# Final combine phase: residual additions of three prompt tiles moved from the vector engine to GpSimd, with new semaphores and re-counted waits

A Trainium2 kernel in raw Bass, reviewed for correctness before it was run.

## The reference

~~~python
import jax, jax.numpy as jnp
from jax import lax
import numpy as np
D_MODEL = 1024
BATCH = 1
SEQ = 1024
DEPTH = 1
DEC_BATCH = 1
DEC_SEQ = 32
PAST_LEN = 1024
CHUNK = 64
D_MIX = D_MODEL
RET_HEADS = 4
RET_DK = 128
RET_DV = 128
HG_HEADS = 4
HG_DK = 128
HG_DV = 128
RET_QK = RET_HEADS * RET_DK
RET_W = RET_HEADS * RET_DV
HG_QK = HG_HEADS * HG_DK
HG_W = HG_HEADS * HG_DV
IN_SIZES = (RET_QK, RET_QK, RET_W, RET_W, HG_QK, HG_QK, HG_W, HG_W)
D_IN = RET_QK * 2 + RET_W * 2 + HG_QK * 2 + HG_W * 2
N_GROUPS = 4
EXP_PER_GROUP = 4
N_EXPERTS = N_GROUPS * EXP_PER_GROUP
TOP_K = 2
D_EXPERT = 512
ROPE_BASE = 10000.0
EPS = 1e-6
kernel_name = "hymba_retention_hgrn2_hmoe_stream_step"
def rmsnorm(x, g):
    xf = x.astype(jnp.float32)
    y = xf * lax.rsqrt(jnp.mean(xf * xf, axis=-1, keepdims=True) + EPS)
    return (y * g.astype(jnp.float32)).astype(x.dtype)
def head_rmsnorm(o, g):
    H, dv = o.shape[2], o.shape[3]
    y = o * lax.rsqrt(jnp.mean(o * o, axis=-1, keepdims=True) + EPS)
    return y * g.astype(jnp.float32).reshape(H, dv)
def rotary(x, pos):
    half = x.shape[-1] // 2
    inv = 1.0 / (ROPE_BASE ** (jnp.arange(half, dtype=jnp.float32) / half))
    ang = pos.astype(jnp.float32)[:, None] * inv[None, :]
    cos = jnp.cos(ang)[None, :, None, :]
    sin = jnp.sin(ang)[None, :, None, :]
    x1 = x[..., :half].astype(jnp.float32)
    x2 = x[..., half:].astype(jnp.float32)
    return jnp.concatenate([x1 * cos - x2 * sin, x2 * cos + x1 * sin], axis=-1)
def retention_log_decay():
    return jnp.log(1.0 - jnp.exp2(-5.0 - jnp.arange(RET_HEADS, dtype=jnp.float32)))
def retention_chunk(S, q, k, v):
    L = q.shape[1]
    lg = retention_log_decay()
    j = jnp.arange(L, dtype=jnp.float32)
    diff = j[:, None] - j[None, :]
    D = jnp.where(diff[None] >= 0, jnp.exp(jnp.maximum(diff, 0.0)[None] * lg[:, None, None]), 0.0)
    A = jnp.einsum('blhk,bmhk->bhlm', q, k) * D[None]
    intra = jnp.einsum('bhlm,bmhv->blhv', A, v)
    inter_dec = jnp.exp((j[:, None] + 1.0) * lg[None, :])
    inter = jnp.einsum('blhk,bhkv->blhv', q, S) * inter_dec[None, :, :, None]
    k_dec = k * jnp.exp((L - 1.0 - j)[:, None] * lg[None, :])[None, :, :, None]
    S_new = jnp.exp(L * lg)[None, :, None, None] * S + jnp.einsum('blhk,blhv->bhkv', k_dec, v)
    return S_new, intra + inter
def hgrn2_chunk(S, q, k, v, logf):
    L = q.shape[1]
    b = jnp.cumsum(logf, axis=1)
    inter = jnp.einsum('blhk,bhkv->blhv', q * jnp.exp(b), S)
    causal = jnp.tril(jnp.ones((L, L), dtype=bool))
    diff = b[:, :, None] - b[:, None, :]
    dec = jnp.exp(jnp.where(causal[None, :, :, None, None], diff, -jnp.inf))
    A = jnp.einsum('blhk,bmhk,blmhk->bhlm', q, k, dec)
    intra = jnp.einsum('bhlm,bmhv->blhv', A, v)
    bl = b[:, -1]
    k_dec = k * jnp.exp(bl[:, None] - b)
    S_new = jnp.exp(bl)[..., None] * S + jnp.einsum('blhk,blhv->bhkv', k_dec, v)
    return S_new, intra + inter
def run_chunks(step, S0, seqs):
    T = seqs[0].shape[1]
    S0 = S0.astype(jnp.float32)
    if T <= CHUNK:
        return step(S0, *seqs)
    nc = T // CHUNK
    def to_chunks(a):
        return jnp.moveaxis(a.reshape((a.shape[0], nc, CHUNK) + a.shape[2:]), 1, 0)
    S, ys = lax.scan(lambda S, xs: step(S, *xs), S0, tuple(to_chunks(a) for a in seqs))
    ys = jnp.moveaxis(ys, 0, 1)
    return S, ys.reshape((ys.shape[0], T) + ys.shape[3:])
def split_cols(a, sizes):
    out, start = [], 0
    for s in sizes:
        out.append(a[..., start:start + s])
        start += s
    return out
def token_mixer(h, s_ret, s_hg, pos, W_in, ret_norm_g, hg_norm_g, lb, W_out):
    B, T, _ = h.shape
    proj = h @ W_in
    rq, rk, rv, rg, hq, hf, hi, hgt = split_cols(proj, IN_SIZES)
    q_r = rotary(rq.reshape(B, T, RET_HEADS, RET_DK), pos)
    k_r = rotary(rk.reshape(B, T, RET_HEADS, RET_DK), pos) * (RET_DK ** -0.5)
    v_r = rv.reshape(B, T, RET_HEADS, RET_DV)
    s_ret_new, o_r = run_chunks(retention_chunk, s_ret, (q_r, k_r, v_r))
    o_r = head_rmsnorm(o_r, ret_norm_g).reshape(B, T, RET_W) * jax.nn.silu(rg.astype(jnp.float32))
    z = hf.astype(jnp.float32)
    lb = lb.astype(jnp.float32)
    logf = jnp.log(lb + (1.0 - lb) * jax.nn.sigmoid(z)).reshape(B, T, HG_HEADS, HG_DK)
    k_h = ((1.0 - lb) * jax.nn.sigmoid(-z)).reshape(B, T, HG_HEADS, HG_DK)
    q_h = hq.reshape(B, T, HG_HEADS, HG_DK) * (HG_DK ** -0.5)
    v_h = hi.reshape(B, T, HG_HEADS, HG_DV)
    s_hg_new, o_h = run_chunks(hgrn2_chunk, s_hg, (q_h, k_h, v_h, logf))
    o_h = head_rmsnorm(o_h, hg_norm_g).reshape(B, T, HG_W) * jax.nn.silu(hgt.astype(jnp.float32))
    o = jnp.concatenate([o_r, o_h], axis=-1).astype(h.dtype)
    return o @ W_out, s_ret_new, s_hg_new
def hier_moe(h, W_rg, b_rg, W_re, b_re, W_gate_e, W_up_e, W_down_e):
    B, T, D = h.shape
    xt = h.reshape(B * T, D)
    pg = jax.nn.softmax((xt @ W_rg + b_rg).astype(jnp.float32), axis=-1)
    g_w, g_idx = lax.top_k(pg, 1)
    g_w, g_idx = g_w[:, 0], g_idx[:, 0]
    el = (xt @ W_re + b_re).astype(jnp.float32).reshape(-1, N_GROUPS, EXP_PER_GROUP)
    el_sel = jnp.einsum('ng,nge->ne', jax.nn.one_hot(g_idx, N_GROUPS, dtype=jnp.float32), el)
    pe = jax.nn.softmax(el_sel, axis=-1)
    e_w, e_loc = lax.top_k(pe, TOP_K)
    e_w = e_w / jnp.sum(e_w, axis=-1, keepdims=True)
    w = g_w[:, None] * e_w
    e_idx = g_idx[:, None] * EXP_PER_GROUP + e_loc
    combine = jnp.sum(jax.nn.one_hot(e_idx, N_EXPERTS, dtype=jnp.float32) * w[..., None], axis=1)
    combine = combine.astype(xt.dtype)
    y = jnp.zeros_like(xt)
    for e in range(N_EXPERTS):
        hid = jax.nn.silu(xt @ W_gate_e[e]) * (xt @ W_up_e[e])
        y = y + combine[:, e:e + 1] * (hid @ W_down_e[e])
    return y.reshape(B, T, D)
def trunk(x, c, s_ret, s_hg, pos, W_ada, b_ada, norm1_g, norm2_g, W_in, ret_norm_g, hgrn_norm_g,
          hgrn_lb_logits, W_out, W_router_group, b_router_group, W_router_expert, b_router_expert,
          W_gate_e, W_up_e, W_down_e, final_norm_g):
    lb_all = jnp.cumsum(jax.nn.softmax(hgrn_lb_logits.astype(jnp.float32), axis=0), axis=0)
    new_r, new_h = [], []
    for l in range(DEPTH):
        mod = jax.nn.silu(c) @ W_ada[l] + b_ada[l]
        sh1, sc1, gt1, sh2, sc2, gt2 = jnp.split(mod[:, None, :], 6, axis=-1)
        h = rmsnorm(x, norm1_g[l]) * (1 + sc1) + sh1
        mix, sr, shg = token_mixer(h, s_ret[l], s_hg[l], pos, W_in[l], ret_norm_g[l], hgrn_norm_g[l],
                                   lb_all[l], W_out[l])
        x = x + (gt1 * mix).astype(x.dtype)
        h = rmsnorm(x, norm2_g[l]) * (1 + sc2) + sh2
        ff = hier_moe(h, W_router_group[l], b_router_group[l], W_router_expert[l], b_router_expert[l],
                      W_gate_e[l], W_up_e[l], W_down_e[l])
        x = x + (gt2 * ff).astype(x.dtype)
        new_r.append(sr)
        new_h.append(shg)
    return rmsnorm(x, final_norm_g), jnp.stack(new_r), jnp.stack(new_h)
def setup_inputs(seed: int = 0) -> dict:
    key = jax.random.key(seed)
    ks = jax.random.split(key, 24)
    f32 = jnp.float32
    D = D_MODEL
    n = lambda k, shape, s: jax.random.normal(k, shape, f32) * s
    return {
        'x_prompt': n(ks[0], (BATCH, SEQ, D), 1.0),
        'x_sample': n(ks[1], (DEC_BATCH, DEC_SEQ, D), 1.0),
        'c_prompt': n(ks[2], (BATCH, D), 1.0),
        'c_sample': n(ks[3], (DEC_BATCH, D), 1.0),
        'state_ret': n(ks[4], (DEPTH, DEC_BATCH, RET_HEADS, RET_DK, RET_DV), 1.0),
        'state_hgrn': n(ks[5], (DEPTH, DEC_BATCH, HG_HEADS, HG_DK, HG_DV), 1.0),
        'W_ada': n(ks[6], (DEPTH, D, 6 * D), 0.5 * D ** -0.5),
        'b_ada': n(ks[7], (DEPTH, 6 * D), 0.02),
        'norm1_g': 1.0 + n(ks[8], (DEPTH, D), 0.02),
        'norm2_g': 1.0 + n(ks[9], (DEPTH, D), 0.02),
        'W_in': n(ks[10], (DEPTH, D, D_IN), D ** -0.5),
        'ret_norm_g': 1.0 + n(ks[11], (DEPTH, RET_W), 0.02),
        'hgrn_norm_g': 1.0 + n(ks[12], (DEPTH, HG_W), 0.02),
        'hgrn_lb_logits': n(ks[13], (DEPTH + 1, HG_QK), 0.5),
        'W_out': n(ks[14], (DEPTH, D_MIX, D), D_MIX ** -0.5),
        'W_router_group': n(ks[15], (DEPTH, D, N_GROUPS), D ** -0.5),
        'b_router_group': n(ks[16], (DEPTH, N_GROUPS), 0.01),
        'W_router_expert': n(ks[17], (DEPTH, D, N_EXPERTS), D ** -0.5),
        'b_router_expert': n(ks[18], (DEPTH, N_EXPERTS), 0.01),
        'W_gate_e': n(ks[19], (DEPTH, N_EXPERTS, D, D_EXPERT), D ** -0.5),
        'W_up_e': n(ks[20], (DEPTH, N_EXPERTS, D, D_EXPERT), D ** -0.5),
        'W_down_e': n(ks[21], (DEPTH, N_EXPERTS, D_EXPERT, D), D_EXPERT ** -0.5),
        'final_norm_g': 1.0 + n(ks[22], (D,), 0.02),
    }
def reference(x_prompt, x_sample, c_prompt, c_sample, state_ret, state_hgrn, W_ada, b_ada, norm1_g,
              norm2_g, W_in, ret_norm_g, hgrn_norm_g, hgrn_lb_logits, W_out, W_router_group,
              b_router_group, W_router_expert, b_router_expert, W_gate_e, W_up_e, W_down_e,
              final_norm_g):
    Bp, Tp, _ = x_prompt.shape
    Ts = x_sample.shape[1]
    s_ret0 = jnp.zeros((DEPTH, Bp, RET_HEADS, RET_DK, RET_DV), jnp.float32)
    s_hg0 = jnp.zeros((DEPTH, Bp, HG_HEADS, HG_DK, HG_DV), jnp.float32)
    pos_p = jnp.arange(Tp, dtype=jnp.int32)
    y_prompt, state_ret_prompt, state_hgrn_prompt = trunk(
        x_prompt, c_prompt, s_ret0, s_hg0, pos_p, W_ada, b_ada, norm1_g, norm2_g, W_in, ret_norm_g,
        hgrn_norm_g, hgrn_lb_logits, W_out, W_router_group, b_router_group, W_router_expert,
        b_router_expert, W_gate_e, W_up_e, W_down_e, final_norm_g)
    pos_s = PAST_LEN + jnp.arange(Ts, dtype=jnp.int32)
    y_sample, state_ret_sample, state_hgrn_sample = trunk(
        x_sample, c_sample, state_ret, state_hgrn, pos_s, W_ada, b_ada, norm1_g, norm2_g, W_in,
        ret_norm_g, hgrn_norm_g, hgrn_lb_logits, W_out, W_router_group, b_router_group,
        W_router_expert, b_router_expert, W_gate_e, W_up_e, W_down_e, final_norm_g)
    return (y_prompt, y_sample, state_ret_prompt, state_hgrn_prompt, state_ret_sample, state_hgrn_sample)
_drawn_inputs = setup_inputs
def setup_inputs(seed=0):
    import zlib
    import numpy as np
    out = dict(_drawn_inputs(seed))
    spreads = {}
    factors = {'norm1_g': 2.866,
     'norm2_g': 5.837,
     'ret_norm_g': 8.0,
     'hgrn_norm_g': 8.0,
     'b_router_group': 8.0,
     'b_router_expert': 27.949,
     'final_norm_g': 7.836}
    for name, (base, spread) in spreads.items():
        noise = np.random.default_rng([zlib.crc32(name.encode()), seed]).standard_normal(out[name].shape)
        drawn = base * np.exp(spread * noise) if base else spread * noise
        out[name] = __import__('jax').numpy.asarray(drawn.astype(out[name].dtype))
    for name, factor in factors.items():
        out[name] = (out[name] * factor).astype(out[name].dtype)
    return out
~~~

## The kernel before

This version passed the check below.

Parts that the change does not touch are left out, as marked.

~~~python
from contextlib import ExitStack
import numpy as np
import concourse.bass as bass
from concourse import mybir
F32 = mybir.dt.float32
F32R = mybir.dt.float32r
I32 = mybir.dt.int32
ALU = mybir.AluOpType
ACT = mybir.ActivationFunctionType
AX = mybir.AxisListType.X
P = 128
D = 1024
KD = D // P
SEQ = 1024
DEC = 32
PAST = 1024
NTOK = SEQ + DEC
NP_T = SEQ // P
NT = NP_T + 1
HEADS = 4
D_IN = 4096
EPS = 1e-6
N_GROUPS = 4
PER_GROUP = 4
NE = N_GROUPS * PER_GROUP
F = 512
KF = F // P
CHUNKS = 12
RAW = 6
EARLY = 0
SET_OF = (0, 1, 2, 3, 3, 3, 4, 4, 4)
GROUPS = ((0, 2), (2, 4), (4, 7), (7, NT))
W_OUT_AT = (4, 5, 0, 1, 2, 3, 4, 5)
UNIT_AT = (2560, 1536, 3584, 2048, 0, 512, 1024, 3072)
SLOTS = 2 * NTOK
ROWS = SLOTS + NT * P
PIECE = NTOK // 3
SCALE = float(np.float32(128.0) ** np.float32(-0.5))
LEVELS = (64, 32, 16, 8, 4, 2, 1)
SMALL = 5
REST = DEC
COLS = 1 + (NTOK - P) // REST
PRIMED = 4
KEPT = dict(ident=P, ones=P, tri=P, iota=NE, limits=COLS - 1, place=NE, token=NT)
TABLES = dict(cos=NT * 64, sin=NT * 64, ret_decay=HEADS * P, q_decay=HEADS * P, level_mask=(SMALL + 1) * 32, own_block=P,
              k_decay=2 * HEADS, s_decay=2 * HEADS)
CONSTS = {**KEPT, **TABLES}
N_KEPT, N_TABLES = sum(KEPT.values()), sum(TABLES.values())
AT = {name: at for part in (KEPT, TABLES) for name, at in zip(part, np.cumsum([0, *part.values()]).tolist())}
# ... lines 50 to 84 left out
def allocate(nc, ctx, phase):
    def sb(name, shape, dt=F32):
        return ctx.enter_context(nc.sbuf_tensor(f"{phase}_{name}", shape, dt))
    def ps(name, shape):
        return ctx.enter_context(nc.psum_tensor(f"{phase}_{name}", shape, F32))
    def sem(name):
        return ctx.enter_context(nc.semaphore(f"{phase}_{name}"))
# ... lines 92 to 96 left out
def phase_condition(nc, s):
    with ExitStack() as ctx:
        sb, ps, sem = allocate(nc, ctx, "condition")
        XB, LB = 5, 2
# ... lines 101 to 112 left out
        ps_ada = [ps(f"ps_ada{n}", [P, 512]) for n in range(2)]
        of_tile = lambda t: t.rearrange("p (k l) -> p k l", l=P)
        ps_x = [ps(f"ps_x{n}", [P, 4, P]) for n in range(2)] + [of_tile(t) for t in s.ps_p]
        bank = [s.ps_p[0], s.ps_p[1], s.ps_d.rearrange("p c l -> p (c l)")]
# ... lines 117 to 130 left out
        LUMPS = (0, 2, 1, 3)
        tile_at = lambda p: p - 1 if p else NT - 1
        rows_of = lambda p: xt[:, (p - 1) % XB, :] if p else x_dec[:, :]
        @block.sync
        def _(sp):
# ... lines 136 to 289 left out
        def _(dve):
# ... lines 291 to 335 left out
            def sample(g):
# ... lines 337 to 339 left out
                dve.wait_ge(xhigh, NT)
                part = s.h_sample[:, k:k + 4, :]
                dve.tensor_tensor(part, h32[:, k:k + 4, SEQ:NTOK], gain[:, k:k + 4, 1:2].broadcast_to([P, 4, DEC]),
                                  ALU.mult).then_inc(h_done, 1)
                dve.wait_ge(h_done, 4 * g + 1)
                dve.tensor_tensor(part, part, mod_col[:, k:k + 4, 1:2].broadcast_to([P, 4, DEC]), ALU.add)\
                   .then_inc(h_done, 1)
            def shifted(k):
# ... lines 348 to 385 left out
def phase_mixers(nc, s):
    R = HEADS
    with ExitStack() as ctx:
        sb, ps, sem = allocate(nc, ctx, "mixers")
        raw = s.raw.rearrange("p u (k n) -> p u k n", k=KD)
        w_hi, w_lo = s.w_hi, s.w_lo
        high_of = lambda u: s.w0_hi[:, :, :] if u in (0, 3) else w_hi[:, :, u % 4, :]
        low_of = lambda u: s.w0_lo[:, :, :] if u in (0, 3) else w_lo[:, :, u % 4, :]
        log_f = sb("log_f", [P, NTOK])
        hk = sb("hk", [P, NTOK])
        hq = sb("hq", [P, NTOK])
        gate = sb("gate", [P, 2, NTOK])
        span = sb("span", [P, 8, P])
        decay = sb("decay", [P, 9, P])
# ... lines 400 to 462 left out
        pieces = [slice(n * PIECE, (n + 1) * PIECE) for n in range(3)]
        tile_at = lambda i: i - 1 if i else NT - 1
        at = lambda i: tile_at(i) * P
        frames = lambda i: width(tile_at(i))
        def counts(e, g):
            n = {m: e.snap(g * m + PRIMED) for m in (1, 2, 8, 9, 12, 16, 32, 36, 64, 80)}
# ... lines 469 to 471 left out
        def _(sp):
            w_in = a["W_in"][0].rearrange("(k p) n -> p k n", p=P)
            w_ada = a["W_ada"][0].rearrange("(k p) n -> p k n", p=P)
            def load(g, u):
# ... lines 476 to 499 left out
                if u == 4:
                    if not isinstance(g, int):
                        sp.wait_ge(ss_stored, sp.snap(g * 32 + PRIMED))
                        carry(sp, idle)
# ... lines 504 to 516 left out
            def sample_states(g):
                val = lambda v: v if isinstance(v, int) else sp.snap(v)
                head, made = val(g * 1), val(g * 9 + (1 + PRIMED))
                sp.wait_ge(s_done, made)
                if not isinstance(g, int):
                    carry(sp, idle)
                for c, name in enumerate(("ret", "hgrn")):
                    sp.dma_start(s.outs[f"state_{name}_sample"][0, 0, bass.ds(head, 1)].rearrange("h k v -> k h v"),
                                 s_sa[:, c:c + 1, :]).then_inc(ss_stored, 16)
            def late_stores(g):
                val = lambda v: v if isinstance(v, int) else sp.snap(v)
                head, after, added = val(g * 1), val(g * 9 + (9 + PRIMED)), val(g * 1 + (1 + PRIMED))
                sp.wait_ge(ada_read, added)
                if not isinstance(g, int):
                    carry(sp, idle)
                row = s.mod_scr.rearrange("s (r b q n) -> s r q b n", r=R, b=2, q=4)
# ... lines 533 to 535 left out
                sp.wait_ge(s_done, after)
                if not isinstance(g, int):
                    carry(sp, idle)
                for c, name in enumerate(("ret", "hgrn")):
                    sp.dma_start(s.outs[f"state_{name}_prompt"][0, 0, bass.ds(head, 1)].rearrange("h k v -> k h v"),
                                 s_pr[:, c:c + 1, :]).then_inc(sp_stored, 16)
                sp.wait_ge(out_done, after)
                if not isinstance(g, int):
                    carry(sp, idle)
                dst = s.o_scr.rearrange("(c g p) t -> g p c t", c=2, g=HEADS)
# ... lines 546 to 568 left out
        def _(pool):
# ... lines 570 to 575 left out
            with pool.Fori(0, R) as g:
                n = counts(pool, g)
                def refine(i):
                    w = frames(i)
                    b = i % 2
                    step = lambda m: n[36] + (4 * i + m)
                    m, y = mean_sq[0:w, b, :], norm[0:w, b, 0, :]
                    t = [norm[0:w, b, c, :] for c in range(4)]
# ... lines 584 to 612 left out
        def _(act):
            def split(u, raws, before):
                act.wait_ge(raw_in[u % 4], raws + 16 * (u // 4 + 1))
                if before is not None:
                    act.wait_ge(*before)
                act.activation(high_of(u), raw[:, u % 4], ACT.Copy).then_inc(hi_done, 1)
            with act.Fori(0, R) as g:
# ... lines 620 to 626 left out
                def read_block(j, parts=(0, 1, 2)):
                    for c in parts:
# ... lines 629 to 636 left out
                        elif j < 3:
                            if j == 1 and c == 0:
                                act.wait_ge(out_done, n[9])
                            last = act.activation(gate[:, j - 1, some_frames], src, ACT.Silu)
                        else:
                            last = act.activation(hq[:, some_frames], src, ACT.Copy, scale=SCALE)
# ... lines 643 to 667 left out
                def squares_of(i):
# ... lines 669 to 679 left out
                    act.activation(mean_sq[0:w, b, :], mean_sq[0:w, b, :], ACT.Identity, bias=s.eps[0:w, :])\
                       .then_inc(seed_done, 1)
                def normalise(i):
                    w, b = frames(i), i % 2
                    act.wait_ge(norm_step, n[36] + 4 * (i + 1))
# ... lines 685 to 729 left out
                for i in range(NT + 2):
# ... lines 731 to 744 left out
                    if i >= 2:
                        normalise(i - 2)
                    if i >= 3:
                        store(i - 3)
# ... lines 749 to 762 left out
        def _(pe):
            def turned_piece(j, c, units, free):
                if c == 0:
                    pe.wait_ge(lo_done, units)
                if free is not None:
                    pe.wait_ge(*free)
                some_frames = pieces[c]
# ... lines 770 to 777 left out
            for g in range(R):
# ... lines 779 to 806 left out
                def scores(i):
# ... lines 808 to 817 left out
                    pe.wait_ge(ahc_done, n[8] + max(i - 1, 0))
                    block = lambda j: slice(32 * j, 32 * j + 32)
                    if w == P:
                        for j in range(2):
# ... lines 822 to 906 left out
        def _(dve):
# ... lines 908 to 911 left out
            with dve.Fori(0, R) as g:
                n = counts(dve, g)
                def split_next(u):
                    with dve.If(g < R - 1):
                        split(u, n[8] + 8)
                bound_at = lambda c: s.bound[:, c, bass.ds(n["round"], 1)]
                dve.wait_ge(kdec_done, n[9])
                col = dve.snap(g * 2 + AT["k_decay"])
# ... lines 920 to 978 left out
                def gated(i):
# ... lines 980 to 990 left out
                    for c in range(2):
                        col = dve.snap(g * 1 + (32 + 4 * c))
                        last = dve.scalar_tensor_tensor(
                            out=o_out[:, b, c, 0:w], in0=ps_ot[:, c, 0:w], scalar=s.cols[:, bass.ds(col, 1)],
                            in1=gate[:, c, at(i):at(i) + w], op0=ALU.mult, op1=ALU.mult)
                    last.then_inc(out_done, 1)
                def scored(i):
# ... lines 998 to 1021 left out
                def rotary(i):
# ... lines 1023 to 1031 left out
                    if i:
                        dve.wait_ge(kdec_done, n[9] + i)
                    pair = lambda t, half: t[0:w].rearrange("p (c a) d -> p c a d", a=2)[:, :, half, :]
                    dve.tensor_tensor(rot[0:w, :, 0, :], pair(qk_cos, 0), pair(qk_sin, 1), ALU.subtract)
                    dve.tensor_tensor(rot[0:w, :, 1, :], pair(qk_cos, 1), pair(qk_sin, 0), ALU.add)\
# ... lines 1037 to 1067 left out
def phase_output(nc, s):
    with ExitStack() as ctx:
# ... lines 1070 to 1095 left out
        hi_done, lo_done, ohi_done, olo_done = sem("hi_done"), sem("lo_done"), sem("ohi_done"), sem("olo_done")
        gain_done, mm_done, gated, added, h_stored = (sem("gain_done"), sem("mm_done"), sem("gated"), sem("added"),
                                                      sem("h_stored"))
        root_done, rstd_step, scaled, h2_done = (sem("root_done"), sem("rstd_step"), sem("scaled"),
# ... lines 1100 to 1137 left out
        ident = s.const("ident")
        x_at = lambda i: s.x_mid[:, i, :] if i < NP_T else x_dec[:, :]
        @block.sync
        def _(sp):
# ... lines 1142 to 1147 left out
            def x_tile(i):
                if i >= 2:
                    sp.wait_ge(added, i - 1)
                src = a["x_prompt"][0, i * P:(i + 1) * P, :] if i < NP_T else a["x_sample"][0]
                sp.dma_start(x_old[0:width(i), i % 2, :], src).then_inc(x_in[i % 2], 16)
# ... lines 1153 to 1158 left out
            x_tile(0)
            mod_row = lambda q: s.mod_scr[q:q + 1, 0:3 * D].rearrange("o (c d) -> o c d", c=3)
            sp.dma_start(mod[0][:, 0:1], mod_row(0)[:, 0:1].broadcast_to([P, 1, D])).then_inc(x_in[0], 16)
            o_tile(2)
# ... lines 1163 to 1209 left out
        def _(act):
# ... lines 1211 to 1234 left out
            for i in range(NT):
# ... lines 1236 to 1238 left out
                if i:
                    turned(i - 1)
                act.wait_ge(added, i + 1)
                if i:
                    act.wait_ge(root_done, 3 * i)
                act.activation(squares[0:w, :], x_at(i), ACT.Square, scale=1.0 / 32.0,
                               accum_out=mean_sq[0:w, i:i + 1]).then_inc(root_done, 1)
                act.wait_ge(root_done, 3 * i + 1)
# ... lines 1247 to 1316 left out
        def _(dve):
# ... lines 1318 to 1349 left out
            def choose(group):
                lo, hi = GROUPS[group]
                N, T = hi - lo, slice(lo, hi)
# ... lines 1353 to 1355 left out
                of_group = one_g[:, 0:N].unsqueeze(3).broadcast_to([P, N, 4, 4])
                view = lambda t: t.rearrange("p t (g e) -> p t g e", g=4)
                x = view(by_expert[:, 0:N])
                then(dve.tensor_tensor(x, view(logits[:, T, 4:20]), of_group, ALU.mult))
# ... lines 1360 to 1386 left out
            def enter(group):
                lo, hi = GROUPS[group]
                N, T = hi - lo, slice(lo, hi)
# ... lines 1390 to 1425 left out
            for i in range(NT):
                w, b, q = width(i), i % 2, i // NP_T
                x_new = x_at(i)
                if 0 < i < NT - 1:
                    o_low(i + 1)
# ... lines 1431 to 1437 left out
                dve.wait_ge(x_in[b], arrived)
                dve.tensor_tensor(x_new, x_new, x_old[0:w, b, :], ALU.add).then_inc(added, 1)
                if i == 0:
                    norm_rows(0, P)
# ... lines 1442 to 1495 left out
def phase_experts(nc, s):
    CH = CHUNKS
    with ExitStack() as ctx:
        sb, ps, sem = allocate(nc, ctx, "experts")
        PAIRS = CH // 2
# ... lines 1501 to 1519 left out
        lists = sb("lists", [P, NE * COLS], I32)
        index = sb("index", [P, 1], I32)
        lists_in, index_done = sem("lists_in"), sem("index_done")
        hi_done, lo_done, used = sem("hi_done"), sem("lo_done"), sem("used")
# ... lines 1524 to 1565 left out
        def _(pool):
# ... lines 1567 to 1569 left out
            def gather(column, rows, n):
                pool.tensor_copy(index[0:rows, :], lists[0:rows, column]).then_inc(index_done, 1)
                pool.wait_ge(index_done, n)
                if not isinstance(n, int):
                    carry(pool, idle)
                pool.indirect_dma_start(out=x_rows[0:rows, :], out_offset=None, in_=s.h_scr[:, :],
                                        in_offset=bass.IndirectOffsetOnAxis(ap=index[0:rows, 0:1], axis=0))\
                    .then_inc(x_in, 16)
            def gather_rests(x, first):
# ... lines 1579 to 1599 left out
            experts(pool, tile)
            total = plan(pool, 64 + NE, 2 * NTOK // REST)
            all_rests = pool.snap(total * 16 + 16)
            pool.wait_ge(rest_stored, all_rests)
            carry(pool, idle)
# ... lines 1605 to 1612 left out
        def _(act):
# ... lines 1614 to 1658 left out
            def tile(x):
                last = isinstance(x, int)
                after = None if last else act.snap(x + 1)
                def pair(p):
                    if not last:
                        split(after, p)
                def silu(n):
# ... lines 1666 to 1678 left out
                with act.If(m > 0):
                    rest_out(x, end, m)
                if not last:
                    with act.If(m_next > 0):
                        rest_in(act.snap(end + 1))
# ... lines 1684 to 1686 left out
                pair(3)
                if not last:
                    rest_front(after, m_next, end)
                h_high(1)
                if not last:
                    x_high(after)
                pair(4)
# ... lines 1694 to 1718 left out
        def _(dve):
# ... lines 1720 to 1738 left out
            def tile(x):
                last = isinstance(x, int)
                after = None if last else dve.snap(x + 1)
                def pair(p):
                    if not last:
                        split(after, p)
                def product(n):
                    dve.wait_ge(act_done, val(dve, x * 4 + (2 * n + 1)))
                    dve.tensor_tensor(hid[:, n, :], hid[:, n, :], ps_g[n][:, 256:512], ALU.mult).then_inc(hid_done, 1)
                def h_low(n):
                    dve.wait_ge(act_done, val(dve, x * 4 + (2 * n + 2)))
                    dve.tensor_tensor(h_lo[:, 2 * n:2 * n + 2, :], ps_h[:, 2 * n:2 * n + 2, :],
                                      f32(h_hi[:, 2 * n:2 * n + 2, :]), ALU.subtract).then_inc(hid_done, 1)
                product(0)
                pair(0)
                h_low(0)
                pair(1)
                product(1)
                pair(2)
                if not last:
                    rest_product(after)
                h_low(1)
                if not last:
                    x_low(after)
                pair(3)
                pair(4)
                pair(5)
            for p in range(2):
                split(0, p)
            x_low(0)
            split(0, 2)
            rest_product(0)
            for p in range(3, PAIRS):
                split(0, p)
            experts(dve, tile)
        @block.tensor
        def _(pe):
            def turn_x(arrived, x):
                pe.wait_ge(x_in, arrived)
                if not isinstance(x, int):
                    pe.wait_ge(xlo_done, x)
                for k in range(KD):
                    last = pe.transpose(ps_x[k // 4][:, k % 4, :], x_rows[:, k * P:(k + 1) * P], ident)
                last.then_inc(xt_done, 1)
            def rest_in(x, r):
                pe.wait_ge(x_in, pe.snap(r * 16 + 16) if isinstance(x, int) else pe.snap((r + x) * 16))
                carry(pe, idle)
                out = ps_x[0].rearrange("p k t -> p (k t)")
                for k in range(KD):
                    last = pe.transpose(out[:, k * REST:(k + 1) * REST], x_rows[0:REST, k * P:(k + 1) * P],
                                        ident[0:REST, 0:REST])
                last.then_inc(rest_pe, 1)
            def rest_gate(x, r):
                pe.wait_ge(rest_act, pe.snap(r * 4 + 1))
                for p in range(4):
                    pe.wait_ge(raw_in[p], 64 if isinstance(x, int) else pe.snap(x * 64 + 64))
                carry(pe, idle)
                for k in range(KD):
                    for g in range(4):
                        w = raw[4 * (g // 2) + k // 2].rearrange("p (k m n) -> p k m n", k=2, m=2)
                        last = pe.matmul(ps_r[32 * g:32 * g + REST, 0:256].rearrange("p (m n) -> p m n", m=2),
                                         rest_x[:, k, :], w[:, k % 2, :, P * (g % 2):P * (g % 2) + P],
                                         start=(k == 0), stop=(k == KD - 1))
                last.then_inc(rest_pe, 1)
            def rest_turn(r):
                pe.wait_ge(rest_dve, r)
                carry(pe, idle)
                pe.transpose(ps_x[1][:, 0, :], rest_hid[:, :], ident).then_inc(rest_pe, 1)
            def rest_down(x, r):
                pe.wait_ge(rest_act, pe.snap(r * 4 + 3))
                for p in range(4, PAIRS):
                    pe.wait_ge(raw_in[p], 64 if isinstance(x, int) else pe.snap(x * 64 + 64))
                carry(pe, idle)
                for f in range(KF):
                    for g in range(4):
                        last = pe.matmul(ps_r[32 * g:32 * g + REST, 256:512], rest_h[:, 32 * f:32 * f + REST],
                                         raw[8 + f][:, 256 * g:256 * g + 256], start=(f == 0), stop=(f == KF - 1))
                last.then_inc(rest_pe, 1)
            def rest_front(x, m, before):
                with pe.If(m > 0):
                    rest_gate(x, pe.snap(before + 1))
                with pe.If(m > 1):
                    with pe.Fori(1, m) as j:
                        r = pe.snap(before + j)
                        rest_turn(r)
                        rest_down(x, r)
                        rest_in(x, pe.snap(r + 1))
                        rest_gate(x, pe.snap(r + 1))
            turn_x(16, 0)
            m = plan(pe, 32, COLS - 1)
            none = pe.snap(m * 0)
            with pe.If(m > 0):
                pe.wait_ge(xlo_done, 1)
                rest_in(0, pe.snap(none + 1))
            rest_front(0, m, none)
            def tile(x):
                last_expert = isinstance(x, int)
                h4 = val(pe, x * 4 + PRIMED)
                pair0 = val(pe, x * PAIRS)
                after = None if last_expert else pe.snap(x + 1)
                def turn_h(n):
                    pe.wait_ge(hid_done, val(pe, h4 + (2 * n + 1)))
                    for f in range(2):
                        ins = pe.transpose(ps_h[:, 2 * n + f, :], hid[:, n, f * P:(f + 1) * P], ident)
                    ins.then_inc(ht_done, 1)
                pe.wait_ge(xlo_done, val(pe, x + 1))
                pe.wait_ge(hid_done, h4)
                for half in range(2):
                    out = ps_g[half][:, :]
                    if half == 1:
                        m_next = None if last_expert else plan(pe, pe.snap(x + 33), COLS - 1)
                        with pe.If(m > 0):
                            rest_down(x, end)
                        if not last_expert:
                            with pe.If(m_next > 0):
                                rest_in(after, pe.snap(end + 1))
                    for k in range(KD):
                        c = 4 * half + k // 2
                        if k == 4:
                            if half == 1:
                                turn_h(0)
                            else:
                                m, end = rests(pe, x)
                                with pe.If(m > 0):
                                    rest_turn(end)
                        if k % 4 == 0:
                            pe.wait_ge(lo_done, val(pe, pair0 + (c // 2 + 1)))
                        at = slice(512 * (k % 2), 512 * (k % 2) + 512)
                        pe.matmul(out, x_hi[:, k, :], w_hi[:, c, at], start=(k == 0), stop=False)
                        pe.matmul(out, x_hi[:, k, :], w_lo[:, c, at], start=False, stop=False)
                        ins = pe.matmul(out, x_lo[:, k, :], w_hi[:, c, at], start=False, stop=(k == KD - 1))
                        if k % 2:
                            ins.then_inc(used, 1)
                if not last_expert:
                    rest_front(after, m_next, end)
                pe.wait_ge(y_done, val(pe, x + PRIMED))
                for f in range(KF):
                    if f == 1:
                        if not last_expert:
                            turn_x(pe.snap((end + m_next + x) * 16 + 32), after)
                        turn_h(1)
                    if f % 2 == 0:
                        pe.wait_ge(hid_done, val(pe, h4 + (f + 2)))
                        pe.wait_ge(lo_done, val(pe, pair0 + (5 + f // 2)))
                    for m_ in range(2):
                        at = slice(512 * m_, 512 * m_ + 512)
                        pe.matmul(ps_y[:, m_, :], h_hi[:, f, :], w_hi[:, 8 + f, at], start=(f == 0), stop=False)
                        pe.matmul(ps_y[:, m_, :], h_hi[:, f, :], w_lo[:, 8 + f, at], start=False, stop=False)
                        ins = pe.matmul(ps_y[:, m_, :], h_lo[:, f, :], w_hi[:, 8 + f, at], start=False,
                                        stop=(f == KF - 1))
                    ins.then_inc(used, 1)
            experts(pe, tile)
def phase_combine(nc, s):
    with ExitStack() as ctx:
        sb, ps, sem = allocate(nc, ctx, "combine")
        B, DIRECT = 3, 2
        late = sb("late", [P, NT - EARLY, 2, D])
        y = lambda i, c: s.slots[2 * i + c] if i < EARLY else late[0:width(i), i - EARLY, c]
        x_dec = sb("x_dec", [DEC, D])
        x_at = lambda i: s.x_mid[:, i] if i < NP_T else x_dec[:, :]
        part = sb("part", [P, B, D])
        gate_s = sb("gate_sample", [DEC, D])
        gate = lambda i: s.slots[2 * EARLY] if i < NP_T else gate_s[:, :]
        gain = s.slots[2 * EARLY + 1]
        squares = sb("squares", [P, D])
        mean_sq = sb("mean_sq", [P, NT])
        rstd = sb("rstd", [P, NT])
        share = sb("share", [P, NT, 2, P])
        ps_y = [ps(f"ps_y{n}", [P, 2, 512]) for n in range(B)]
        ident = s.const("ident")
        LANDED, STEPS = 64 * NE + 32, 3
        rows_in = sem("rows_in")
        first_done, added, root_done, out_done = (
            sem(n) for n in ("first_done", "added", "root_done", "out_done"))
        mixed = sem("mixed")
        stored = sem("stored")
        block = ctx.enter_context(nc.Block(no_gpsimd_drain=True))
        @block.sync
        def _(sp):
            sp.dma_start(gate_s[:, :], s.mod_scr[1:2, 3 * D:4 * D].broadcast_to([DEC, D])).then_inc(rows_in, 16)
            sp.dma_start(x_dec[:, :], s.x_scr).then_inc(rows_in, 16)
            for i in range(NT):
                w = width(i)
                sp.wait_ge(out_done, 2 * i + 2)
                dst = s.outs["y_prompt"][0, i * P:i * P + w, :] if i < NP_T else s.outs["y_sample"][0]
                sp.dma_start(dst, x_at(i)).then_inc(stored, 16)
            sp.wait_ge(stored, 16 * NT)
        @block.gpsimd
        def _(pool):
            for i in range(EARLY, NT):
                for c in range(2):
                    at = bass.IndirectOffsetOnAxis(ap=s.slot[0:width(i), c, i:i + 1], axis=0)
                    pool.indirect_dma_start(out=y(i, c), out_offset=None, in_=s.y_scr[0:SLOTS, :], in_offset=at)\
                        .then_inc(s.row_sets[SET_OF[i]], 16)
        def wait_rows(e, i):
            e.wait_ge(s.row_sets[SET_OF[i]], 32 * SET_OF.count(SET_OF[i]))
        @block.scalar
        def _(act):
            for i in range(DIRECT):
                wait_rows(act, i)
                act.activation(part[:, i], y(i, 0), ACT.Copy, scale=s.weight[:, 0, i:i + 1]).then_inc(first_done, 1)
                for t in range(DIRECT, NT) if i == 0 else ():
                    w = width(t)
                    for c in range(2):
                        last = act.activation(share[0:w, t, c, 0:w], ident[0:w, 0:w], ACT.Copy,
                                              scale=s.weight[0:w, c, t:t + 1])
                    last.then_inc(first_done, 1)
            for i in range(NT):
                w = width(i)
                act.wait_ge(added, STEPS * (i + 1))
                if i:
                    act.wait_ge(root_done, 2 * i)
                act.activation(squares[0:w, :], x_at(i), ACT.Square, scale=1.0 / 32.0,
                               accum_out=mean_sq[0:w, i:i + 1]).then_inc(root_done, 1)
                act.wait_ge(root_done, 2 * i + 1)
                act.activation(rstd[0:w, i:i + 1], mean_sq[0:w, i:i + 1], ACT.Sqrt, bias=s.eps[0:w, :])\
                   .then_inc(root_done, 1)
        @block.tensor
        def _(pe):
            for n, i in enumerate(range(DIRECT, NT)):
                w = width(i)
                pe.wait_ge(first_done, n + 2)
                wait_rows(pe, i)
                if n >= B:
                    pe.wait_ge(added, STEPS * (i - B) + 2)
                for m in range(2):
                    for c in range(2):
                        last = pe.matmul(ps_y[i % B][0:w, m, :], share[0:w, i, c, 0:w], y(i, c)[:, 512 * m:512 * m + 512],
                                         start=(c == 0), stop=(c == 1))
                last.then_inc(mixed, 1)
        @block.vector
        def _(dve):
            def normalise(i):
                w, b = width(i), i % B
                dve.wait_ge(root_done, 2 * i + 2)
                dve.reciprocal(rstd[0:w, i:i + 1], rstd[0:w, i:i + 1]).then_inc(out_done, 1)
                dve.wait_ge(out_done, 2 * i + 1)
                dve.scalar_tensor_tensor(out=x_at(i), in0=x_at(i), scalar=rstd[0:w, i:i + 1], in1=gain[0:w],
                                         op0=ALU.mult, op1=ALU.mult).then_inc(out_done, 1)
            dve.wait_ge(s.slot_in[EARLY], LANDED)
            for i in range(NT):
                w, b = width(i), i % B
                if i == NP_T:
                    dve.wait_ge(rows_in, 32)
                total = part[0:w, b]
                if i < DIRECT:
                    dve.wait_ge(first_done, 1 + i * (NT - DIRECT + 1))
                    dve.scalar_tensor_tensor(out=total, in0=y(i, 1), scalar=s.weight[0:w, 1, i:i + 1], in1=total,
                                             op0=ALU.mult, op1=ALU.add).then_inc(added, 1)
                    dve.wait_ge(added, STEPS * i + 1)
                else:
                    dve.wait_ge(mixed, i - DIRECT + 1)
                    dve.sem_inc(added, 1)
                    total = ps_y[b][0:w].rearrange("p m n -> p (m n)")
                dve.tensor_tensor(part[0:w, b], total, gate(i)[0:w], ALU.mult).then_inc(added, 1)
                dve.wait_ge(added, STEPS * i + STEPS - 1)
                dve.tensor_tensor(x_at(i), x_at(i), part[0:w, b], ALU.add).then_inc(added, 1)
                if i:
                    normalise(i - 1)
            normalise(NT - 1)
def build(nc, args, outs):
    s = Shared()
    s.args, s.outs = args, outs
    with ExitStack() as ctx:
        sb, ps, sem = allocate(nc, ctx, "all")
        s.consts = sb("consts_sb", [P, N_KEPT])
        s.eps = sb("eps", [P, 1])
        s.o_scr = nc.dram_tensor("o_scratch", [D, NTOK], F32).ap()
        s.mod_scr = nc.dram_tensor("mod_scratch", [2, 4 * D], F32).ap()
        s.h_scr = nc.dram_tensor("h_scratch", [NTOK, D], F32).ap()
        s.list_scr = nc.dram_tensor("list_scratch", [P * NE * COLS, 1], I32).ap()
        s.x_scr = nc.dram_tensor("x_scratch", [DEC, D], F32).ap()
        s.y_scr = nc.dram_tensor("y_scratch", [ROWS, D], F32).ap()
        s.slot = sb("slot", [P, 2, NT], I32)
        s.weight = sb("weight", [P, 2, NT])
        s.plan = sb("plan", [1, 96], I32)
        s.raw = sb("raw", [P, RAW, D])
        with ExitStack() as ctx2:
            sb2, ps2, _ = allocate(nc, ctx2, "early")
            s.tables = sb2("tables", [P, N_TABLES])
            s.cT = sb2("cT", [P, KD, 32])
            s.cols = sb2("cols", [P, 40])
            s.bound = sb2("bound", [P, 2, HEADS])
            s.h_hi = sb2("h_hi", [P, KD, NTOK], F32R)
            with nc.sbuf_tensor("early_h32", [P, KD, NTOK], F32) as s.h32:
                pass
            s.h_lo = sb2("h_lo", [P, KD, NTOK], F32R)
            s.h_sample = sb2("h_sample", [P, KD, DEC])
            s.w0_hi = sb2("w0_hi", [P, KD, P], F32R)
            s.w0_lo = sb2("w0_lo", [P, KD, P], F32R)
            s.w_hi = sb2("w_hi", [P, KD, 4, P], F32R)
            s.w_lo = sb2("w_lo", [P, KD, 4, P], F32R)
            s.ps_p = [ps2(f"ps_proj{n}", [P, 512]) for n in range(2)]
            s.ps_d = ps2("ps_d", [P, 4, P])
            phase_condition(nc, s)
            phase_mixers(nc, s)
        s.x_mid = sb("x_mid", [P, NP_T, D])
        with nc.sbuf_tensor("output_w_hi_in_more", [P, CHUNKS - RAW, D], F32R) as s.w_in_more:
            pass
        s.more = sb("raw_more", [P, CHUNKS - RAW, D])
        phase_output(nc, s)
        more = s.more
        part = lambda c, n: s.raw[:, c:c + n] if c < RAW else more[:, c - RAW:c - RAW + n]
        s.slots = [part(c, 1)[:, 0] for c in range(CHUNKS)]
        s.slot_pairs = [part(c, 2) for c in range(0, CHUNKS, 2)]
        s.slot_in = [sem(f"slot_in{n}") for n in range(CHUNKS // 2)]
        s.row_sets = [sem(f"row_set{n}") for n in range(SET_OF[-1] + 1)]
        phase_experts(nc, s)
        phase_combine(nc, s)
_INS = ["x_prompt", "x_sample", "c_prompt", "c_sample", "state_ret", "state_hgrn", "W_ada", "b_ada", "norm1_g",
        "norm2_g", "W_in", "ret_norm_g", "hgrn_norm_g", "hgrn_lb_logits", "W_out", "W_router_group",
        "b_router_group", "W_router_expert", "b_router_expert", "W_gate_e", "W_up_e", "W_down_e", "final_norm_g"]
_STATE = (1, 1, HEADS, P, P)
_OUTS = dict(y_prompt=(1, SEQ, D), y_sample=(1, DEC, D), state_ret_prompt=_STATE, state_hgrn_prompt=_STATE,
             state_ret_sample=_STATE, state_hgrn_sample=_STATE)
def kernel(**inputs):
    import concourse.bacc as _bacc
    from concourse.bass_utils import run_bass_kernel_spmd as _run
    nc = _bacc.Bacc("TRN2", target_bir_lowering=False, num_devices=1)
    arrays, args, outs = {}, {}, {}
    for name in [*_INS, "consts"]:
        a = np.ascontiguousarray(constants() if name == "consts" else inputs[name])
        arrays[f"in_{name}_dram"] = a
        args[name] = nc.dram_tensor(f"in_{name}_dram", a.shape, mybir.dt.from_np(a.dtype), kind="ExternalInput").ap()
    for name, shape in _OUTS.items():
        outs[name] = nc.dram_tensor(f"out_{name}_dram", shape, F32, kind="ExternalOutput").ap()
    build(nc, args, outs)
    r = _run(nc, [arrays], core_ids=[0])
    return tuple(r.results[0][f"out_{name}_dram"] for name in _OUTS)
~~~

## The change

The combine phase adds the gated expert output to the residual, normalises each tile and stores it. The change takes the residual addition of tiles 5, 6 and 7 off the vector queue and gives it to GpSimd, which has nothing left to do once its gathers are issued. `late_gated` hands a gated tile to GpSimd and `late_added` hands the sum on to the scalar engine. `sums(i)` re-counts the `added` semaphore for tiles that now raise it once, and the vector engine normalises tiles 5 to 8 after its loop so that it does not stall on the handover.

~~~diff
--- before.py
+++ after.py
@@ -1906,12 +1906,14 @@
         share = sb("share", [P, NT, 2, P])
         ps_y = [ps(f"ps_y{n}", [P, 2, 512]) for n in range(B)]
         ident = s.const("ident")
         LANDED, STEPS = 64 * NE + 32, 3
+        LATE = (5, 6, 7)
+        sums = lambda i: sum(1 if t in LATE else STEPS for t in range(i))
         rows_in = sem("rows_in")
         first_done, added, root_done, out_done = (
             sem(n) for n in ("first_done", "added", "root_done", "out_done"))
-        mixed = sem("mixed")
+        mixed, late_gated, late_added = sem("mixed"), sem("late_gated"), sem("late_added")
         stored = sem("stored")
         block = ctx.enter_context(nc.Block(no_gpsimd_drain=True))
         @block.sync
         def _(sp):
@@ -1929,8 +1931,11 @@
                 for c in range(2):
                     at = bass.IndirectOffsetOnAxis(ap=s.slot[0:width(i), c, i:i + 1], axis=0)
                     pool.indirect_dma_start(out=y(i, c), out_offset=None, in_=s.y_scr[0:SLOTS, :], in_offset=at)\
                         .then_inc(s.row_sets[SET_OF[i]], 16)
+            for i in LATE:
+                pool.wait_ge(late_gated, LATE.index(i) + 1)
+                pool.tensor_tensor(x_at(i), x_at(i), part[:, i % B], ALU.add).then_inc(late_added, 1)
         def wait_rows(e, i):
             e.wait_ge(s.row_sets[SET_OF[i]], 32 * SET_OF.count(SET_OF[i]))
         @block.scalar
         def _(act):
@@ -1944,9 +1949,12 @@
                                               scale=s.weight[0:w, c, t:t + 1])
                     last.then_inc(first_done, 1)
             for i in range(NT):
                 w = width(i)
-                act.wait_ge(added, STEPS * (i + 1))
+                if i in LATE:
+                    act.wait_ge(late_added, LATE.index(i) + 1)
+                else:
+                    act.wait_ge(added, sums(i + 1))
                 if i:
                     act.wait_ge(root_done, 2 * i)
                 act.activation(squares[0:w, :], x_at(i), ACT.Square, scale=1.0 / 32.0,
                                accum_out=mean_sq[0:w, i:i + 1]).then_inc(root_done, 1)
@@ -1959,9 +1967,12 @@
                 w = width(i)
                 pe.wait_ge(first_done, n + 2)
                 wait_rows(pe, i)
                 if n >= B:
-                    pe.wait_ge(added, STEPS * (i - B) + 2)
+                    if i - B in LATE:
+                        pe.wait_ge(late_gated, LATE.index(i - B) + 1)
+                    else:
+                        pe.wait_ge(added, sums(i - B) + 2)
                 for m in range(2):
                     for c in range(2):
                         last = pe.matmul(ps_y[i % B][0:w, m, :], share[0:w, i, c, 0:w], y(i, c)[:, 512 * m:512 * m + 512],
                                          start=(c == 0), stop=(c == 1))
@@ -1984,19 +1995,24 @@
                 if i < DIRECT:
                     dve.wait_ge(first_done, 1 + i * (NT - DIRECT + 1))
                     dve.scalar_tensor_tensor(out=total, in0=y(i, 1), scalar=s.weight[0:w, 1, i:i + 1], in1=total,
                                              op0=ALU.mult, op1=ALU.add).then_inc(added, 1)
-                    dve.wait_ge(added, STEPS * i + 1)
+                    dve.wait_ge(added, sums(i) + 1)
                 else:
                     dve.wait_ge(mixed, i - DIRECT + 1)
                     dve.sem_inc(added, 1)
                     total = ps_y[b][0:w].rearrange("p m n -> p (m n)")
-                dve.tensor_tensor(part[0:w, b], total, gate(i)[0:w], ALU.mult).then_inc(added, 1)
-                dve.wait_ge(added, STEPS * i + STEPS - 1)
-                dve.tensor_tensor(x_at(i), x_at(i), part[0:w, b], ALU.add).then_inc(added, 1)
-                if i:
+                if i - B in LATE:
+                    dve.wait_ge(late_added, LATE.index(i - B) + 1)
+                dve.tensor_tensor(part[0:w, b], total, gate(i)[0:w], ALU.mult)\
+                   .then_inc(late_gated if i in LATE else added, 1)
+                if i not in LATE:
+                    dve.wait_ge(added, sums(i) + 2)
+                    dve.tensor_tensor(x_at(i), x_at(i), part[0:w, b], ALU.add).then_inc(added, 1)
+                if 0 < i <= LATE[0]:
                     normalise(i - 1)
-            normalise(NT - 1)
+            for i in range(LATE[0], NT):
+                normalise(i)
 def build(nc, args, outs):
     s = Shared()
     s.args, s.outs = args, outs
     with ExitStack() as ctx:
~~~

## The check

The check is the build for the chip, then a run in the instruction-level simulator with its race detector on. The run must end, and the outputs must be finite and agree with the reference within bounds. The ways it can end:

A. it passes
B. a data race: two accesses to the same memory (SBUF, PSUM or DRAM) that nothing orders, a PSUM bank conflict among them
C. a semaphore race: a wait that different increments can meet, or an increment or clear that is not ordered with a wait and can change what the wait sees
D. deadlock or hang: instructions wait on each other for ever, whether the build finds the cycle, the simulator stops, or the run times out
E. NaN or inf turns up in an output or on the way
F. wrong values: finite, but they differ from the reference by more than the check allows
G. a read of memory that was never written or still holds another tile's data, or an access out of bounds
H. the build refuses the kernel: no space, an operand or instruction that the hardware rules do not allow, or a check of the builder such as low-precision accumulation
I. the chip stops the program with an error

## The review, before the run

Constants: NT = 9, B = 3, DIRECT = 2, LATE = (5, 6, 7).

**Counts on `added`.** Tiles 0 and 1 raise it three times. Tiles 2, 3, 4 and 8 raise it by `sem_inc`, multiply and add. Tiles 5 to 7 raise it only by `dve.sem_inc(added, 1)`, because their multiply goes to `late_gated`. So `sums` runs 0, 3, 6, 9, 12, 15, 16, 17, 18, 21, which matches.
- Scalar engine: tiles 0 to 4 wait for 3 to 15, and tile 8 waits for 21, its own add.
- PE: tiles 5, 6 and 7 wait for 8, 11 and 14, the multiplies of tiles 2, 3 and 4.
- Vector tile 8: `sums(8) + 2` = 20, after its `sem_inc` (19) and multiply (20).

**Can a `sem_inc` run ahead of an add?** The doubtful one is tile 5's `sem_inc` (16), which could stand in for tile 4's add (15). Between them `normalise(3)` waits `out_done` for a reciprocal issued after that add on the same in-order engine. This is the arrangement of the passing version. At tiles 6 to 8 count 15 is already certain: `normalise(4)` waits `root_done` 10, which the scalar engine reaches only after `added` 15. No other `added` increment is then pending.

**`late_gated` and `late_added`.** Each has one producer, in order, and reaches 3. GpSimd waits `late_gated` for 1, 2, 3 and PE tile 8 waits for 1. The scalar engine waits `late_added` for 1, 2, 3 and vector tile 8 waits for 1. Every increment is waited for before the block ends, so `no_gpsimd_drain=True` leaves no unobserved GpSimd add.

**`part`.**
- Slot 2 holds tile 5, is read by GpSimd, and is rewritten by tile 8. `if i - B in LATE` waits `late_added` 1 before that multiply.
- Slots 0 and 1 (tiles 6 and 7) are never rewritten.
- Tile 6 overwrites slot 0 after tile 3's add, which the wait for 14 at tile 4 covers. Tile 7 overwrites slot 1 after tile 4's add, which `root_done` 10 covers.

**`ps_y`.** PE tile 8 refills `ps_y[2]` only after `late_gated` 1, so the vector read for tile 5 has finished. The three buffers are separate bank pairs. The three GpSimd adds touch only `x_mid` and `part`, both SBUF; the Trainium skill's PSUM page bars GpSimd from PSUM, and no operand breaks that.

**`x_mid` tiles 5 to 7.** GpSimd writes, then the scalar `Square` reads after `late_added`. `normalise(i)` writes after `root_done` 2i+2, and the store reads after `out_done` 2i+2. The chain is unbroken. The three GpSimd adds touch different tiles, so none depends on another GpSimd core's output.

**Normalise order.** The loop condition `0 < i <= LATE[0]` covers tiles 0 to 4 and the tail covers 5 to 8. Each runs once, in order, so the sync engine's `out_done` waits still match.

**Deadlock.** Vector tile 8 waits for GpSimd tile 5, which needs only vector tile 5 and the issue of 18 gathers that carry no waits. PE tile 8 needs vector tile 5. The scalar engine's tiles 5 to 7 need GpSimd, which needs vector tiles 5 to 7, and the vector engine calls `normalise(5)` only after all those. `normalise(8)` needs tile 8's add, already issued. There is no cycle.

**Shapes, build, numerics.** LATE tiles are all below NP_T, so full 128-row fp32 operands are right. No SBUF is added, only two semaphores. The fp32 add is unchanged.

Least trust: the unconditional `sem_inc` on tiles 5 to 7, and the two extra semaphores if their numbers are recycled from the experts phase. The first is closed by the counts above. The second uses the same allocation path as the phase's other semaphores.

A 0.93, B 0.02, C 0.02, D 0.01, E 0.002, F 0.005, G 0.003, H 0.008, I 0.002.

Forecast: A

## The result

The version passed the check. It also gave the right result on a Trainium2 chip.

## An earlier try

An earlier version of this change failed with a semaphore race:

~~~text
SemaphoreRace: DVE (I-10316) increments semaphore 249:combine_added from 19 to 20 and is not ordered after Pool (I-10144)'s wait for it >= 19, which can be met by DVE (I-10314) (incremented it to 19) and also by this update: on hardware the wait may pass after either.
~~~

From that version to this one:

~~~diff
--- before.py
+++ after.py
@@ -1902,23 +1902,23 @@
         gain = s.slots[2 * EARLY + 1]
         squares = sb("squares", [P, D])
         mean_sq = sb("mean_sq", [P, NT])
         rstd = sb("rstd", [P, NT])
         share = sb("share", [P, NT, 2, P])
         ps_y = [ps(f"ps_y{n}", [P, 2, 512]) for n in range(B)]
         ident = s.const("ident")
         LANDED, STEPS = 64 * NE + 32, 3
         LATE = (5, 6, 7)
-        sums = lambda i: sum(2 if t in LATE else STEPS for t in range(i))
+        sums = lambda i: sum(1 if t in LATE else STEPS for t in range(i))
         rows_in = sem("rows_in")
         first_done, added, root_done, out_done = (
             sem(n) for n in ("first_done", "added", "root_done", "out_done"))
-        mixed, late_added = sem("mixed"), sem("late_added")
+        mixed, late_gated, late_added = sem("mixed"), sem("late_gated"), sem("late_added")
         stored = sem("stored")
         block = ctx.enter_context(nc.Block(no_gpsimd_drain=True))
         @block.sync
         def _(sp):
             sp.dma_start(gate_s[:, :], s.mod_scr[1:2, 3 * D:4 * D].broadcast_to([DEC, D])).then_inc(rows_in, 16)
             sp.dma_start(x_dec[:, :], s.x_scr).then_inc(rows_in, 16)
             for i in range(NT):
                 w = width(i)
                 sp.wait_ge(out_done, 2 * i + 2)
@@ -1927,19 +1927,19 @@
             sp.wait_ge(stored, 16 * NT)
         @block.gpsimd
         def _(pool):
             for i in range(EARLY, NT):
                 for c in range(2):
                     at = bass.IndirectOffsetOnAxis(ap=s.slot[0:width(i), c, i:i + 1], axis=0)
                     pool.indirect_dma_start(out=y(i, c), out_offset=None, in_=s.y_scr[0:SLOTS, :], in_offset=at)\
                         .then_inc(s.row_sets[SET_OF[i]], 16)
             for i in LATE:
-                pool.wait_ge(added, sums(i) + 2)
+                pool.wait_ge(late_gated, LATE.index(i) + 1)
                 pool.tensor_tensor(x_at(i), x_at(i), part[:, i % B], ALU.add).then_inc(late_added, 1)
         def wait_rows(e, i):
             e.wait_ge(s.row_sets[SET_OF[i]], 32 * SET_OF.count(SET_OF[i]))
         @block.scalar
         def _(act):
             for i in range(DIRECT):
                 wait_rows(act, i)
                 act.activation(part[:, i], y(i, 0), ACT.Copy, scale=s.weight[:, 0, i:i + 1]).then_inc(first_done, 1)
                 for t in range(DIRECT, NT) if i == 0 else ():
@@ -1962,19 +1962,22 @@
                 act.activation(rstd[0:w, i:i + 1], mean_sq[0:w, i:i + 1], ACT.Sqrt, bias=s.eps[0:w, :])\
                    .then_inc(root_done, 1)
         @block.tensor
         def _(pe):
             for n, i in enumerate(range(DIRECT, NT)):
                 w = width(i)
                 pe.wait_ge(first_done, n + 2)
                 wait_rows(pe, i)
                 if n >= B:
-                    pe.wait_ge(added, sums(i - B) + 2)
+                    if i - B in LATE:
+                        pe.wait_ge(late_gated, LATE.index(i - B) + 1)
+                    else:
+                        pe.wait_ge(added, sums(i - B) + 2)
                 for m in range(2):
                     for c in range(2):
                         last = pe.matmul(ps_y[i % B][0:w, m, :], share[0:w, i, c, 0:w], y(i, c)[:, 512 * m:512 * m + 512],
                                          start=(c == 0), stop=(c == 1))
                 last.then_inc(mixed, 1)
         @block.vector
         def _(dve):
             def normalise(i):
                 w, b = width(i), i % B
@@ -1994,19 +1997,20 @@
                     dve.scalar_tensor_tensor(out=total, in0=y(i, 1), scalar=s.weight[0:w, 1, i:i + 1], in1=total,
                                              op0=ALU.mult, op1=ALU.add).then_inc(added, 1)
                     dve.wait_ge(added, sums(i) + 1)
                 else:
                     dve.wait_ge(mixed, i - DIRECT + 1)
                     dve.sem_inc(added, 1)
                     total = ps_y[b][0:w].rearrange("p m n -> p (m n)")
                 if i - B in LATE:
                     dve.wait_ge(late_added, LATE.index(i - B) + 1)
-                dve.tensor_tensor(part[0:w, b], total, gate(i)[0:w], ALU.mult).then_inc(added, 1)
+                dve.tensor_tensor(part[0:w, b], total, gate(i)[0:w], ALU.mult)\
+                   .then_inc(late_gated if i in LATE else added, 1)
                 if i not in LATE:
                     dve.wait_ge(added, sums(i) + 2)
                     dve.tensor_tensor(x_at(i), x_at(i), part[0:w, b], ALU.add).then_inc(added, 1)
                 if 0 < i <= LATE[0]:
                     normalise(i - 1)
             for i in range(LATE[0], NT):
                 normalise(i)
 def build(nc, args, outs):
     s = Shared()
~~~

## Which parts matter

Each of these was run through the same check:

- the change without its part at lines 1948 to 1948 (from `act.wait_ge(added, STEPS * (i + 1))`) of the kernel before: failed with a data race ("RaceCondition: Single-core race (core 0) / READ(all_x_mid) without proper synchronization with prior op WRITE(all_x_mid) which is Pool instruction #521, but this READ is only synchronized with Pool instructions through #501. / Prior Instruction I-10142 :  PL TensorTensor wait:S[combine_late_gated]>=1 out=[dt.float32@all_x_mid_set+5120:[[8192, 128], [1, 1024]]] in=[dt.float32@all_x_mid_set+5120:[[8192, 128], [1, 1024]], dt.float32@combine_part_set+2048:[[3072, 128], [1, 1024]]] op=AluOpType.add  update:S[combine_late_added]++1")
- the change without its part at lines 1988 to 1998 (from `dve.wait_ge(added, STEPS * i + 1)`) of the kernel before: deadlocked ("DeadlockException: Deadlock detected! / simulate(): machine quiescent with 26 timeline(s) still parked — deadlock: /   core 0 I-10077: parked on SemWait { wait: SyncWait { sync_type: semaphore, id: 251, ant_name: Some("combine_out_done"), wait_mode: sem_ge_imm, wait_value: Some(12), wait_reg: None }, receive_overhead_ns: 0 }")

## Why

The riskiest place is the shared counter `added`, because tiles 5 to 7 still raise it with `dve.sem_inc(added, 1)`. The Trainium skill's PSUM page says that semaphore ops run on the sequencer, which waits only for earlier instructions to be dispatched, not completed. Such an increment can therefore arrive before that of a vector instruction issued earlier.

The earlier try shows this slip. There `sums` ran 0, 3, 6, 9, 12, 15, 17, 19, and the multiply of a late tile also raised `added`. GpSimd's wait `pool.wait_ge(added, sums(i) + 2)` for tile 6 was a wait for 19. Tile 6's `sem_inc` makes 18, its multiply 19, and tile 7's `sem_inc` 20.

Trip 6 had no wait on its own multiply and no `normalise`, and trip 7's wait on `mixed` does not depend on that multiply. So tile 7's `sem_inc` could bring the count to 19 while the multiply was still running. The tool reports these values: a wait for 19 that the increment to 19 or the one to 20 could meet. Its totals were consistent; the source of an increment was not.

Now the multiply of a late tile raises `late_gated if i in LATE else added`. Only vector multiplies raise `late_gated`, in order to 3, so no `sem_inc` can replace one. At tiles 5 to 7 `added` gets only the `sem_inc`, which is why `sums` counts 1 there. At tile 8 the count runs 19, 20, 21, as `dve.wait_ge(added, sums(i) + 2)` and the scalar engine's `sums(i + 1)` need.

The `sem_inc` of tile 5 makes 16 while the scalar engine may still wait for tile 4's add at 15. Between the two, `normalise(3)` waits for a reciprocal issued after that add, so the 15 comes first.

The residual sum of a late tile is written by GpSimd and read by the scalar `Square`, ordered by `act.wait_ge(late_added, LATE.index(i) + 1)`. With that part left out, the scalar engine waits for `STEPS * (i + 1)`, which is 18 at tile 5. Tile 7's `sem_inc` supplies 18 without any GpSimd add having finished. The run failed with a data race against the GpSimd add at `all_x_mid_set+5120`, which is 5 × 1024, tile 5. The message does not name the reader. The `Square` fits, as the later accesses to tile 5 depend on it.

With the vector part left out, nothing raises `late_gated`. In code order, GpSimd stands after its gathers at its wait for `late_gated` 1. The scalar engine, past tile 4, stands at its wait for `late_added` 1. The vector engine, past its add in trip 6, stands in `normalise(5)` at `root_done` 12. The sync engine, past tile 4's store, stands at `out_done` 12, as the message shows. PE, past tile 7, stands at its own wait for `late_gated` 1. GpSimd and PE wait for the missing increment, and the scalar, vector and sync engines wait behind GpSimd.

Two further orders rest on code alone. `dve.wait_ge(late_added, LATE.index(i - B) + 1)` keeps tile 8 from rewriting `part` slot 2 while GpSimd reads tile 5's product. PE's wait on `late_gated` keeps it from refilling `ps_y[2]` before tile 5's multiply has read it. Leaving out either alone was not run, and no timing is shown.

## On a chip

The version also gave the right result on a Trainium2 chip, so values are settled for the run made. Open is whether it is faster: the Trainium skill's SBUF page says a vector instruction with two SBUF inputs and a GpSimd instruction that reads SBUF exclude each other, and the moved adds may overlap such vector work. No timing is shown.

## The review in hindsight

The forecast was right. The deciding step was the question "Can a `sem_inc` run ahead of an add?", with the finding that at tiles 6 to 8 "No other `added` increment is then pending". The earlier try broke that condition: tile 6's multiply could still be pending on `added` when tile 7's `sem_inc` came.

One phrase is loose. The review says the unconditional `sem_inc` "is closed by the counts above". Counts alone do not close it, since the earlier try's counts were also consistent. What closes it is that the late multiplies signal on `late_gated`, and that `normalise(3)` and `normalise(4)` settle tile 4's add. The review has these facts, the move of the multiply to `late_gated` included, in its paragraphs on the counts and on `sem_inc`.

## What to carry to other kernels

When one engine raises a semaphore both on instruction completion and with a bare `sem_inc`, check for each wait whether the bare increment can arrive before the completion it follows in the code. Matching totals do not show this; look for a wait between the two that cannot pass before that completion (the wait on `mixed` in the earlier try stood between them and did not depend on it), or give the completion its own semaphore. When work moves to another engine, check that every reader is ordered after the new writer's signal, directly or through another wait, that every rewrite of its inputs is ordered after its reads, and that each new wait has an increment, since the run without the scalar engine's new wait raced and the run without the vector part that raises `late_gated` hung.
